# A change to a kernel

A Trainium2 kernel in raw Bass. Each change is traced through the code before it is run; then its result is given, and at the end why.

## The inputs

From the reference program:

~~~python
D_MODEL = 1024
BATCH = 1
SEQ = 1024
DEPTH = 1
DEC_BATCH = 8
DEC_SEQ = 1
PAST_LEN = 2048
PAGE_SIZE = 128
A_HEADS = 8
A_KV_HEADS = 2
A_HEAD_DIM = 64
A_GROUP = A_HEADS // A_KV_HEADS
WINDOW = 128
N_BUCKETS = 32
MAX_DISTANCE = 128
A_Q_COLS = A_HEADS * A_HEAD_DIM
A_KV_COLS = A_KV_HEADS * A_HEAD_DIM
POOL_WINDOWS = (2, 4, 8, 16)
POOL_GROUPS = 4
POOL_GROUP_W = 128
POOL_W = POOL_GROUPS * POOL_GROUP_W
POOL_BUF = 15
C_HEADS = 4
C_HEAD_DIM = 128
C_W = C_HEADS * C_HEAD_DIM
C_CHUNK = 128
N_BRANCH = 3
IN_COLS = A_Q_COLS + 2 * A_KV_COLS + POOL_W + 4 * C_W + 2 * C_HEADS + N_BRANCH * D_MODEL
PEER_HEADS = 8
PEER_DK = 256
N_KEYS = 128
N_EXPERTS = N_KEYS * N_KEYS
PEER_TOPK = 16
PEER_BLOCK = 256
EPS = 1e-6
kernel_name = "hybrid_swa_pool_mlstm_peer_step"
~~~

The reference program's inputs, by name, type and shape:

~~~text
x_prompt: float32 [1, 1024, 1024]
x_sample: float32 [8, 1, 1024]
cache_k: float32 [1, 8, 128, 2, 64]
cache_v: float32 [1, 8, 128, 2, 64]
state_pool: float32 [1, 8, 15, 512]
state_mlstm_c: float32 [1, 8, 4, 128, 128]
state_mlstm_n: float32 [1, 8, 4, 128]
state_mlstm_m: float32 [1, 8, 4]
rel_bias: float32 [32, 8]
norm1_g: float32 [1, 1024]
w_in: float32 [1, 1024, 6408]
q_norm_g: float32 [1, 64]
k_norm_g: float32 [1, 64]
attn_sink: float32 [1, 8]
w_pool: float32 [1, 4, 128, 128]
pool_scale: float32 [1, 512]
b_igate: float32 [1, 4]
b_fgate: float32 [1, 4]
h_norm_g: float32 [1, 128]
w_br_a: float32 [1, 512, 1024]
w_br_b: float32 [1, 512, 1024]
w_br_c: float32 [1, 512, 1024]
w_out: float32 [1, 1024, 1024]
norm2_g: float32 [1, 1024]
peer_wq: float32 [1, 1024, 2048]
peer_k1: float32 [1, 128, 128]
peer_k2: float32 [1, 128, 128]
peer_u: float32 [1, 16384, 1024]
peer_v: float32 [1, 16384, 1024]
~~~

## The kernel

This version passes the check below. Parts that the changes do not touch are left out, as marked.

~~~python
import math
from contextlib import ExitStack
import numpy as np
import concourse.bass as bass
from concourse import mybir
F32, U32 = mybir.dt.float32, mybir.dt.uint32
ALU, ACT, AX = mybir.AluOpType, mybir.ActivationFunctionType, mybir.AxisListType
P = 128
D = 1024
KC = D // P
SEQ, NS = 1024, 8
PASSES = 4
TOK = SEQ // PASSES
NT = TOK // P
# ... lines 15 to 19 left out
CH, CD = 4, 128
CD1 = CD + 1
PH, PK = 8, 16
# ... lines 23 to 27 left out
ZC = 210
NZ = 16
ZW = ZC * NZ
OC = 128
NO = D // OC
# ... lines 33 to 38 stand in the diff
R_QK, R_HN, R_GB, R_SINK = 0, 640, 768, 776
# ... lines 40 to 43 left out
pooled_ready hist_done qk_tr pin_tr cq_tr ck_tr cs_mm arow_mm S_mm scores_mm bcast_mm inter_mm ST_tr intra_mm
state_mm PT_tr PV_mm pooly_mm yaT_tr""".split()
# ... lines 46 to 52 stand in the diff
        self.order, self.n = order, len(order)
    def step(self, name):
        return 1 if name in self.order else 0
    def at(self, name, rounds=0):
        return self.n * rounds + self.order.index(name) + 1
# ... lines 58 to 63 left out
SMP = {"p": Steps("c_tr", "b_xtr", "b_tr", "a_bmm", "a_qtr", "a_ktr", "b_mm", "c_bc", "a_smm", "a_str", "c_hmm",
    "a_ptr", "a_pv", "sample_s", "xb_mm"),
       "a": Steps("m_sig", "c_T", "b_T", "a_kT", "c_e", "c_ln", "c_x", "a_s", "a_es", "a_p", "c_hr", "a_ya", "t_sel",
# ... lines 67 to 75 stand in the diff
}
def build(nc, x_prompt, x_sample, cache_k, cache_v, state_pool, st_c, st_n, st_m, rel, relr, consts, rows, cols,
# ... lines 78 to 80 left out
    scr_qk = nc.dram_tensor("scr_qk", [NS, 2, CH * CD], F32).ap()
# ... lines 82 to 85 left out
    with ctx:
# ... lines 87 to 92 left out
        ps = ctx.enter_context(nc.psum_tensor("ps", [P, 8, 512], F32))
# ... lines 94 to 109 left out
        dgs = sb("dgs", [P, RING, P])
        xx = sb("xx", [P, 2 * D])
# ... lines 112 to 119 left out
        yT = sb("yT", [P, 12, TOK])
        arena = sb("arena", [P, NT * ZW + 2048 + RING * 2 * D])
        R = sb("R", [P, 4 * D])
# ... lines 123 to 131 left out
        bias = arena[:, NT * ZW:NT * ZW + 2048]
        ring = arena[:, NT * ZW + 2048:NT * ZW + 2048 + RING * 2 * D].rearrange("p (r n) -> p r n", r=RING)
# ... lines 134 to 156 left out
        scratch = yT[:, 2:12, :].rearrange("p k n -> p (k n)")
        ssb, srep = (scratch[:, i * 2 * NT * P:(i + 1) * 2 * NT * P].rearrange("p (k t n) -> p k t n", k=2, t=NT) for i in range(2))
# ... lines 159 to 168 stand in the diff
        psum_s, pool_s_in = X[:, 620:652].rearrange("p (c n) -> p c n", c=4), X[:, 652:684].rearrange("p (c n) -> p c n", c=4)
        vT, coT, bc = X[:, 684:716], X[:, 716:748], X[:, 748:876].rearrange("p (k m) -> p k m", k=4)
        q32, k32, n32, t32 = (X[0:NP, 876 + P * i:876 + P * (i + 1)] for i in range(4))
# ... lines 172 to 174 left out
        cq, num, num2, hh, hq, hms_s, hinv_s, hr_s, us = (X[:, 1548 + 32 * i:1580 + 32 * i] for i in range(9))
# ... lines 176 to 191 left out
            return (P, NT) if p < PASSES else (NS, 1)
# ... lines 193 to 198 stand in the diff
            sp.dma_start(spool[0:NS * HIST, :], state_pool.rearrange("n r c -> (n r) c")).then_inc(s["b_n"], 16)
            sp.dma_start(relrep, relr).then_inc(s["c_load"], 16)
            sp.dma_start(sbuck, consts[0:32, C_SBUCK:C_ALL]).then_inc(s["c_load"], 16)
            sp.dma_start(misc, sinkcol).then_inc(s["c_load"], 16)
            sp.dma_start(selT, selmat[:, 0:NS]).then_inc(s["c_load"], 16)
# ... lines 204 to 210 stand in the diff
            sp.dma_start(pool_s[:, HIST - 1, :], zs[:, PIN0:PIN0 + 512]).then_inc(s["outs"], 16)
            sp.wait_ge(s["c_scr"], 32)
# ... lines 213 to 221 stand in the diff
            sp.wait_ge(s["kscr"], 64)
            sp.dma_start(Ks, k_s.rearrange("n k c -> k n c")).then_inc(s["k_load"], 16)
            sp.dma_start(Vs, v_s.rearrange("n k c -> k n c")).then_inc(s["k_load"], 16)
            sp.wait_ge(s["smp_v"], SMP["v"].at("c_mt"))
# ... lines 226 to 233 stand in the diff
            for h in range(CH):
                tr(ps[:, 0, h * NS:(h + 1) * NS], zs[:, CV0 + h * CD1:CV0 + h * CD1 + CD], id8)
# ... lines 236 to 240 left out
            last.then_inc(s["smp_p"], SMP["p"].step("b_xtr"))
            pe.wait_ge(s["b_n"], 16)
# ... lines 243 to 249 stand in the diff
                last = tr(ps[:, 4, j * NS:(j + 1) * NS], zs[:, j * P:(j + 1) * P], id8)
            last.then_inc(s["smp_p"], SMP["p"].step("a_qtr"))
            pe.wait_ge(s["k_load"], 32)
# ... lines 253 to 284 left out
        def sample_scalar(act):
# ... lines 286 to 313 left out
            f(yT[:, 0:4, 0:NS], ps[:, 4, 0:32].rearrange("p (n j) -> p j n", j=AG), ACT.Copy).then_inc(s["smp_a"], SMP["a"].step("a_ya"))
        def sample_vector(dve):
            v = nc.vector
            n = PASSES + 1
            scale = float(CD) ** -0.5
            dve.wait_ge(s["evac_a"], NT * NZ * PASSES + 4 + NZ)
            sq = R[0:NS, 0:640]
            v.tensor_tensor(sq, zs[:, 0:640], zs[:, 0:640], ALU.mult).then_inc(s["smp_v"], SMP["v"].step("q_sq_ready"))
            dve.wait_ge(s["smp_v"], SMP["v"].at("q_sq_ready"))
            v.tensor_reduce(ss40[0:NS, 0:10], sq.rearrange("p (h d) -> p h d", d=AD), AX.X, ALU.add).then_inc(s["smp_v"], SMP["v"].step("q_ss_ready"))
            dve.wait_ge(s["smp_v"], SMP["v"].at("q_ss_ready"))
            v.tensor_scalar(ms40[0:NS, 0:10], ss40[0:NS, 0:10], 1.0 / AD, EPS, ALU.mult, ALU.add).then_inc(s["smp_v"], SMP["v"].step("q_ms40"))
# ... lines 326 to 329 left out
            v.tensor_tensor(zq, zq, r40[0:NS, 0:10].unsqueeze(2).broadcast_to([NS, 10, AD]), ALU.mult).then_inc(s["smp_v"], SMP["v"].step("q_qk_scaled"))
# ... lines 331 to 333 left out
            for c, w in enumerate(POOLW):
                last = v.tensor_reduce(psum_s[:, c, :], full[:, c, :, 16 - w:16], AX.X, ALU.add)
            last.then_inc(s["smp_v"], SMP["v"].step("b_s1"))
            dve.wait_ge(s["smp_v"], SMP["v"].at("b_s1"))
# ... lines 338 to 345 stand in the diff
            v.tensor_scalar(c1[:, 6:7], c1[:, 1:2], 0.0, None, ALU.min).then_inc(s["smp_v"], SMP["v"].step("c_lf0"))
            v.tensor_tensor(t32, q32, k32, ALU.mult).then_inc(s["smp_v"], SMP["v"].step("c_qk"))
            dve.wait_ge(s["smp_v"], SMP["v"].at("c_qk"))
            v.tensor_reduce(c1[:, 16:17], t32, AX.X, ALU.add).then_inc(s["smp_v"], SMP["v"].step("c_qk1"))
            dve.wait_ge(s["smp_v"], SMP["v"].at("c_qk1"))
            v.tensor_tensor(t32, q32, n32, ALU.mult).then_inc(s["smp_v"], SMP["v"].step("c_nq"))
            dve.wait_ge(s["smp_v"], SMP["v"].at("c_nq"))
            v.tensor_reduce(c1[:, 17:18], t32, AX.X, ALU.add).then_inc(s["smp_v"], SMP["v"].step("c_nq1"))
            dve.wait_ge(s["smp_a"], SMP["a"].at("c_ln"))
            dve.wait_ge(s["smp_v"], SMP["v"].at("c_lf0"))
            v.tensor_tensor(c1[:, 7:8], c1[:, 6:7], c1[:, 5:6], ALU.subtract).then_inc(s["smp_v"], SMP["v"].step("c_lf"))
            dve.wait_ge(s["smp_v"], SMP["v"].at("c_lf"))
            v.tensor_tensor(c1[:, 18:19], c1[:, 7:8], c1[:, 2:3], ALU.add).then_inc(s["smp_v"], SMP["v"].step("c_i"))
            dve.wait_ge(s["smp_v"], SMP["v"].at("c_i"))
            v.tensor_tensor(c1[:, 8:9], c1[:, 18:19], c1[:, 0:1], ALU.max).then_inc(s["smp_v"], SMP["v"].step("c_mt"))
# ... lines 361 to 363 left out
            v.tensor_scalar(c1[:, 11:12], c1[:, 8:9], -1.0, None, ALU.mult).then_inc(s["smp_v"], SMP["v"].step("c_d"))
            dve.wait_ge(s["smp_a"], SMP["a"].at("c_x"))
            v.tensor_copy(c1[:, 19:20], c1[:, 12:13])
            v.tensor_scalar(c1[:, 20:21], c1[:, 13:14], scale, None, ALU.mult).then_inc(s["smp_v"], SMP["v"].step("c_S"))
            dve.wait_ge(s["smp_v"], SMP["v"].at("c_S"))
            dve.wait_ge(s["smp_v"], SMP["v"].at("c_nq1"))
            v.tensor_tensor(c1[:, 21:22], c1[:, 20:21], c1[:, 16:17], ALU.mult).then_inc(s["smp_v"], SMP["v"].step("c_den0"))
            dve.wait_ge(s["smp_v"], SMP["v"].at("c_den0"))
            v.scalar_tensor_tensor(c1[:, 23:24], c1[:, 17:18], c1[:, 19:20], c1[:, 21:22], ALU.mult, ALU.add).then_inc(s["smp_v"], SMP["v"].step("c_den1"))
            dve.wait_ge(s["smp_v"], SMP["v"].at("c_den1"))
            v.scalar_tensor_tensor(c1[:, 25:26], c1[:, 23:24], -1.0, c1[:, 23:24], ALU.mult, ALU.max).then_inc(s["smp_v"], SMP["v"].step("c_denabs"))
            dve.wait_ge(s["smp_v"], SMP["v"].at("c_denabs"))
            v.tensor_tensor(c1[:, 24:25], c1[:, 25:26], c1[:, 14:15], ALU.max).then_inc(s["smp_v"], SMP["v"].step("c_den2"))
# ... lines 377 to 381 left out
            v.tensor_scalar(t32, k32, c1[:, 20:21], None, ALU.mult).then_inc(s["smp_v"], SMP["v"].step("c_nn1"))
            dve.wait_ge(s["smp_v"], SMP["v"].at("c_nn1"))
            v.scalar_tensor_tensor(n32, n32, c1[:, 19:20], t32, ALU.mult, ALU.add).then_inc(s["smp_v"], SMP["v"].step("c_nn2"))
            dve.wait_ge(s["smp_p"], SMP["p"].at("a_qtr"))
# ... lines 386 to 398 stand in the diff
            dve.wait_ge(s["smp_v"], SMP["v"].at("a_b"))
            v.scalar_tensor_tensor(Ls, ps[0:64, 4, 0:P], float(AD) ** -0.5, bias_s, ALU.mult, ALU.add).then_inc(s["smp_v"], SMP["v"].step("a_l"))
            dve.wait_ge(s["smp_v"], SMP["v"].at("a_l"))
            v.tensor_reduce(am, Ls, AX.X, ALU.max).then_inc(s["smp_v"], SMP["v"].step("a_m1"))
            dve.wait_ge(s["smp_v"], SMP["v"].at("a_m1"))
            v.tensor_tensor(amx, am, misc[:, 0:1], ALU.max).then_inc(s["smp_v"], SMP["v"].step("a_m2"))
            dve.wait_ge(s["smp_v"], SMP["v"].at("a_m2"))
# ... lines 406 to 413 stand in the diff
            v.tensor_tensor(num, num, num2, ALU.add).then_inc(s["smp_v"], SMP["v"].step("c_n2"))
            dve.wait_ge(s["smp_v"], SMP["v"].at("c_n2"))
# ... lines 416 to 422 stand in the diff
            dve.wait_ge(s["smp_v"], SMP["v"].at("a_den"))
            v.reciprocal(ard, adn).then_inc(s["smp_v"], SMP["v"].step("a_rd"))
            dve.wait_ge(s["smp_v"], SMP["v"].at("a_rd"))
            v.tensor_scalar(Ls, Ls, ard, None, ALU.mult).then_inc(s["smp_v"], SMP["v"].step("a_pn"))
            dve.wait_ge(s["smp_p"], SMP["p"].at("c_hmm"))
            v.tensor_scalar(hms_s, ps[:, 5, 0:NP], 1.0 / CD, EPS, ALU.mult, ALU.add).then_inc(s["smp_v"], SMP["v"].step("c_hms"))
# ... lines 429 to 431 left out
            v.tensor_copy(PTs, ps[:, 6, 0:64]).then_inc(s["smp_v"], SMP["v"].step("a_PT"))
            dve.wait_ge(s["smp_a"], SMP["a"].at("c_hr"))
            v.tensor_tensor(hh, hh, hr_s, ALU.mult).then_inc(s["smp_v"], SMP["v"].step("c_hy"))
            dve.wait_ge(s["smp_v"], SMP["v"].at("c_hy"))
            dve.wait_ge(s["smp_a"], SMP["a"].at("m_sig"))
# ... lines 437 to 448 stand in the diff
            pe.wait_ge(s["q_evac"], 2 * PH * (PASSES + 1) + 2)
# ... lines 450 to 461 left out
        def sample_experts_scalar(act):
            f = nc.scalar.activation
            act.wait_ge(s["smp_p"], SMP["p"].at("sample_s"))
            f(ssb[0:64, :, 0, :], ps[0:64, 2:4, 0:NKEY], ACT.Copy).then_inc(s["smp_a"], SMP["a"].step("t_sel"))
            act.wait_ge(s["esub"], PH * PASSES + 1)
# ... lines 467 to 472 stand in the diff
                k = 2 * j % 8
                f(gel[0:64, k:k + 2], dots[0:64, k:k + 2], ACT.Gelu).then_inc(s["gelud"], 1)
        def sample_experts_vector(dve, topk):
# ... lines 476 to 494 left out
            dve.wait_ge(s["slot_free"], BASE + PK + RING)
            v.tensor_tensor(xin[0:NS, 0, :].rearrange("p (q n) -> p q n", q=2), xin[0:NS, 0, :].rearrange("p (q n) -> p q n", q=2),
# ... lines 497 to 504 stand in the diff
                                             bass.IndirectOffsetOnAxis(ap=eidx[0:64, 0, j:j + 1], axis=0)).then_inc(got[j % RING], 16)
        @block.sync
        def _(sp):
            def at(t, off, ap):
                return bass.AP(tensor=t.tensor, offset=off, ap=ap)
# ... lines 510 to 535 left out
            def load_tile(g, t):
                n = g * NT + t
                sp.wait_ge(s["scr_out"], 32 * (g + 1))
                if n:
                    sp.wait_ge(s["y_out"], 16 * n)
                sp.dma_start(xcur, xs_scr[g][:, t, :]).then_inc(s["cur_in"], 16)
                sp.dma_start(xres, x2_scr[g][:, t, :]).then_inc(s["cur_in"], 16)
            def store_tile(g, t):
                sp.wait_ge(s["y_final"], g * NT + t + 2)
                sp.dma_start(y_p[g][:, t, :], xres).then_inc(s["y_out"], 16)
            for p in range(PASSES + 1):
                tiles = tokens(p)[1]
                if p < PASSES:
                    if p:
# ... lines 550 to 562 stand in the diff
# ... lines 563 to 571 left out
                if p == PASSES - 1:
# ... lines 573 to 576 left out
                    sp.dma_start(pool_p, z[P - HIST:P, last, PIN0:PIN0 + 512]).then_inc(s["outs"], 16)
                    sp.wait_ge(s["state_out_sb"], 1)
# ... lines 579 to 586 stand in the diff
                gain(1, 2 * p + 1)
                if p < PASSES:
                    sp.wait_ge(s["xs_ready"], norms(p, 1, NT - 1) + 1)
# ... lines 590 to 607 stand in the diff
            mm = nc.tensor.matmul
# ... lines 609 to 625 left out
            def project(p):
                rows_, tiles = tokens(p)
                with pe.Fori(0, NZ // 2) as i:
                    for k in range(2):
                        pe.wait_ge(w_in[k], 16 * (p * UNITS // 2 + 1) + 16 * i)
                        wv = wbuf[:, k, :].rearrange("p (c n) -> p c n", c=KC)
                        for t in range(tiles):
                            pe.wait_ge(s["evac_a"], NT * NZ * p + 4 - 2 * tiles + t + 1 + k * tiles + 2 * tiles * i)
                            for c in range(KC):
# ... lines 635 to 641 stand in the diff
# ... lines 642 to 745 left out
            def merge(p):
                rows_, tiles = tokens(p)
                tok = rows_ * tiles
                with pe.Fori(0, KC // 2) as i:
                    for k in range(6):
# ... lines 751 to 758 left out
                        for c in range(4):
# ... lines 760 to 767 stand in the diff
                with pe.Fori(0, NO // 2) as i:
# ... lines 769 to 779 left out
            def find(p):
                rows_, tiles = tokens(p)
                tok = rows_ * tiles
                with pe.Fori(0, PH) as h:
# ... lines 784 to 791 left out
                    if p < PASSES:
                        for k in range(2):
                            pe.wait_ge(s["q_evac"], 2 * PH * p + 2 + k + 1 + 2 * h)
                            pe.wait_ge(s["s_evac"], 2 * PH * p + k + 1 + 2 * h)
                            for t in range(NT):
# ... lines 797 to 818 stand in the diff
                    experts_begin(p - 1, 0)
                project(p)
                branches(p)
                if p:
                    experts_begin(p - 1, 1)
                merge(p)
# ... lines 825 to 844 stand in the diff
            f = nc.scalar.activation
            def norm(p, which):
# ... lines 847 to 862 left out
            def project(p):
                rows_, tiles = tokens(p)
                with act.Fori(0, NZ // 2) as i:
                    for k in range(2):
                        for t in range(tiles):
# ... lines 868 to 874 stand in the diff
# ... lines 875 to 926 left out
            def merge(p):
                rows_, tiles = tokens(p)
                tok = rows_ * tiles
                with act.Fori(0, KC // 2) as i:
                    for k in range(6):
                        b = k % 3
# ... lines 933 to 940 stand in the diff
                with act.Fori(0, PH) as h:
# ... lines 942 to 948 left out
                    if p < PASSES:
                        act.wait_ge(s["idx1"], PH * p + 1 + h)
# ... lines 951 to 963 stand in the diff
                norm(p, 0)
                project(p)
                branches(p)
# ... lines 967 to 975 stand in the diff
# ... lines 976 to 981 left out
        def _(dve):
# ... lines 983 to 993 left out
            def norm(p, which):
# ... lines 995 to 997 left out
                v.tensor_scalar(ms4[0:rows_, 0:tiles], ssq[0:rows_, 0:tiles], 1.0 / D, EPS, ALU.mult, ALU.add).then_inc(s["ms_ready"], 1)
                dve.wait_ge(s["ms_ready"], n)
# ... lines 1000 to 1006 stand in the diff
                                           ALU.mult, ALU.mult).then_inc(s["xs_ready"], 1)
            def branches(p):
                n = p + 1
                dve.wait_ge(s["evac_a"], NT * NZ * n + 4)
                sq = R[:, 0:NT * 640].rearrange("p (t n) -> p t n", t=NT)
# ... lines 1012 to 1163 left out
            def merge(p):
                rows_, tiles = tokens(p)
                tok = rows_ * tiles
                if p < PASSES:
# ... lines 1168 to 1173 stand in the diff
                        n = 3 * KC * p + k
# ... lines 1175 to 1191 stand in the diff
                    for k in range(2):
# ... lines 1193 to 1297 left out
            def experts_begin(g, t):
                n = g * NT + t
                dve.wait_ge(s["gate_ready"], PH * (g + 1) + 1)
                if n:
                    dve.wait_ge(s["diagd"], n * P)
# ... lines 1303 to 1311 stand in the diff
                    if j % 2 == 1:
                        dve.wait_ge(s["gelud"], base // 2 + j // 2 + 1 + RING // 2 * b)
                        dve.wait_ge(s["slot_free"], base + j + 1 + RING * b)
                        for q in (j - 1, j):
                            v.tensor_scalar(dgs[:, q, :], ident, gel[:, q:q + 1], gcur[:, bass.ds(RING * b + q, 1)],
                                            ALU.mult, ALU.mult).then_inc(s["diagd"], 1)
            def experts_end(g, t):
                n = g * NT + t
                dve.wait_ge(s["slot_free"], RING + P * (n + 1))
                v.tensor_copy(xres, psf[:, 0:D]).then_inc(s["y_final"], 1)
            for p in range(PASSES):
# ... lines 1323 to 1334 left out
                if p:
                    dve.wait_ge(s["ecur_ready"], NT * p)
# ... lines 1337 to 1353 stand in the diff
            for n in STEPS:
# ... lines 1355 to 1368 left out
            def branches(p):
                with pool.Fori(0, NT) as t:
                    here, before = p * NT + 2 + t, p * NT + 1 + t
                    pool.wait_ge(s["pinT_ready"], here)
                    g.tensor_tensor(pA[:, :, 2:144], pinT[:, :, 2:144], pinT[:, :, 1:143], ALU.add).then_inc(s["pool_p"], pooling.step("sum2"))
                    pool.wait_ge(s["pool_p"], pooling.at("sum2", p * NT) + pooling.n * t)
                    g.tensor_tensor(pB[:, 1:4, 4:144], pA[:, 1:4, 4:144], pA[:, 1:4, 2:142], ALU.add).then_inc(s["pool_p"], pooling.step("sum4"))
                    pool.wait_ge(s["pool_p"], pooling.at("sum4", p * NT) + pooling.n * t)
                    g.tensor_tensor(pA[:, 2:4, 8:144], pB[:, 2:4, 8:144], pB[:, 2:4, 4:140], ALU.add).then_inc(s["pool_p"], pooling.step("sum8"))
                    pool.wait_ge(s["pool_p"], pooling.at("sum8", p * NT) + pooling.n * t)
                    g.tensor_tensor(pB[:, 3:4, 16:144], pA[:, 3:4, 16:144], pA[:, 3:4, 8:136], ALU.add).then_inc(s["pool_p"], pooling.step("sum16"))
                    pool.wait_ge(s["pool_p"], pooling.at("sum16", p * NT) + pooling.n * t)
                    g.tensor_tensor(pA[:, 0:4:2, 16:144], pA[:, 0:4:2, 16:144], tab[:, 0:4:2, :], ALU.mult)
                    g.tensor_tensor(pB[:, 1:4:2, 16:144], pB[:, 1:4:2, 16:144], tab[:, 1:4:2, :], ALU.mult).then_inc(s["pool_p"], pooling.step("scaled"))
                    pool.wait_ge(s["pool_p"], pooling.at("scaled", p * NT) + pooling.n * t)
                    pool.wait_ge(s["pin_tr"], here)
                    po = pcs[:, 0:512].rearrange("p (c n) -> p c n", c=4)
                    g.tensor_tensor(po[:, 0:4:2, :], pA[:, 0:4:2, 16:144], pinT[:, 0:4:2, 16:144], ALU.subtract)
                    g.tensor_tensor(po[:, 1:4:2, :], pB[:, 1:4:2, 16:144], pinT[:, 1:4:2, 16:144], ALU.subtract).then_inc(s["pooled_ready"], 1)
                    hold(pool, s["pooled_ready"], here)
                    g.tensor_copy(tab[:, :, 0:16], tab[:, :, 16:32])
                    g.tensor_copy(pinT[:, :, 1:16], pinT[:, :, 129:144]).then_inc(s["hist_done"], 1)
                    pool.wait_ge(s["hist_done"], here)
                    hold(pool, s["scores_mm"], here)
                    g.tensor_copy(kTr[:, 0:P], kTr[:, P:2 * P]).then_inc(s["kT_shift"], 1)
                    hold(pool, s["PV_mm"], here)
                    g.tensor_copy(vprev[:, :], z[:, t, V0:V0 + P]).then_inc(s["v_shift"], 1)
            def experts_begin(n):
                pool.wait_ge(s["gate_ready"], PH * (n // NT + 1) + 1)
                if n:
                    pool.wait_ge(s["idx_slot"], PH * n)
                g.tensor_copy(ecur[:, :], eidx[:, n % NT, :]).then_inc(s["ecur_ready"], 1)
                pool.wait_ge(s["ecur_ready"], n + 1)
            def experts_gather(n, i, first, last):
                for q in range(first, last):
# ... lines 1404 to 1408 left out
                    g.indirect_dma_start(ring[:, q % RING, :], None, uv,
                                         bass.IndirectOffsetOnAxis(ap=islot[:, q:q + 1], axis=0)).then_inc(got[q % RING], 16)
            def experts_tile(n):
# ... lines 1412 to 1431 stand in the diff
           w_br_a, w_br_b, w_br_c, w_out, norm2_g, peer_wq, peer_k1, peer_k2, peer_u, peer_v):
# ... lines 1433 to 1462 left out
    aq, ak, av, pin, cq, ck, cv, ci, cf, co, ga, gb, gc = np.split(w1, pts[:-1], axis=1)
# ... lines 1464 to 1500 left out
    outs = {
        "y_p": (PASSES, P, NT, D), "y_s": (NS, D), "k_p": (P, P), "v_p": (P, P), "pool_p": (HIST, 512), "c_p": (CH, CD, CD),
        "n_p": (CH, CD), "m_p": (1, CH), "k_s": (NS, W, P), "v_s": (NS, W, P), "pool_s": (NS, HIST, 512),
        "c_s": (CD, NS * CH, CD), "n_s": (NS * CH, CD), "m_s": (NS * CH, 1),
    }
# ... lines 1506 to 1517 left out
~~~

## The check

Each version is built for the chip and then run in the instruction-level simulator with its race detector on. The run must end, and the outputs must be finite and agree with the reference within bounds. A version can fail by a data race, a semaphore race, a deadlock, NaN or inf, wrong values, a read of memory that it has not written, or a refusal by the build. The simulator fills memory that was never written with NaN and refuses most reads of bytes that still belong to an earlier tile.

## Change 1, to the kernel above

~~~diff
--- before.py
+++ after.py
@@ -33,6 +33,7 @@
 UNITS = NZ + 3 * KC + NO + 2 * PH
 RING = 8
 BLOCKS = P // RING
+SHARE = [(0, 2), (2, 4), (4, 8)]
 C_ID, C_TRI, C_MASK, C_LAST, C_IOTA, C_CNT, C_BUCK, C_SBUCK = 0, 128, 256, 384, 512, 528, 592, 976
 C_KEEP = 592
 C_ALL = 1104
@@ -46,7 +47,7 @@
 OTHERS = """setup scratch_w scr_out cur_in gcur_ready ecur_ready bias_in g_in x_in ssq ms_ready inv_ready rstd_ready xs_ready xs_tr xT_ready z_mm ones_set
 inv40 r40 qkn absf expf lnf lf_ready co_sig hinv hr16 hy3 hyT_tr ycT_done gate_mm br_mm sig_done prod o_mm
 kq_mm esub eexp idx_slot gelud diagd y_out init_v init_p buck_mm buck_sb state_out_tr state_out_sb
-outs w_in0 w_in1 state_stored state_c_stored b_n c_load c_load2 c_scr k_load kscr smp_a smp_p smp_v
+outs w_in0 w_in1 state_stored state_c_stored b_n c_load c_load2 c_round0 c_round1 c_scr k_load kscr smp_a smp_p smp_v
 stats_v topk_v pool_p""".split()
 class Steps:
     def __init__(self, *order):
@@ -67,9 +68,9 @@
     "t_xb"),
        "v": Steps("q_sq_ready", "q_ss_ready", "q_ms40", "q_qk_scaled", "b_s1", "b_p", "c_m0", "c_abs", "c_lf0", "c_qk", "c_qk1", "c_nq", "c_nq1", "c_lf", "c_i", "c_mt",
     "c_d", "c_S", "c_den0", "c_den1", "c_denabs", "c_den2", "c_rd", "c_dg", "c_nn1", "c_nn2", "a_qT", "a_b",
-    "c_cq", "b_y", "c_cqr", "c_bcs", "a_l", "a_m1", "a_m2", "a_m3", "c_n1", "c_n2", "c_h", "c_h2",
-    "c_u", "a_den", "a_rd", "a_pn", "c_hms", "c_hinv", "a_PT", "c_hy", "c_hy2", "c_y", "c_t1",
-    "c_t2", "c_cn")}
+    "b_y", "c_bcs", "a_l", "a_m1", "a_m2", "a_m3", "c_u",
+    *(f"{step}{r}" for r in range(4) for step in ("c_cq", "c_t1", "c_t2", "c_cqr", "c_cn")), "c_n1", "c_n2", "c_h", "c_h2",
+    "a_den", "a_rd", "a_pn", "c_hms", "c_hinv", "a_PT", "c_hy", "c_hy2", "c_y")}
 PRIMED = {
     "evac_a": 4, "x2_done": 32, "slot_free": RING, "gated": 3, "merged": 1,
     "q_evac": 2, "s_evac": 2, "s_mm": 2, "idx1": 1, "y_final": 1, "tile_v": tile.n, "dotted": 1, "gate_ready": 1,
@@ -159,10 +160,13 @@
         cand, crep = (scratch[:, 4 * NT * P + i * NT * 256:4 * NT * P + (i + 1) * NT * 256] for i in range(2))
         zs = arena[0:NS, 0:ZW]
         NP = NS * CH
-        qb, kb, Cs = (arena[:, ZW + 4096 * i:ZW + 4096 * (i + 1)].rearrange("p (m d) -> p m d", m=NP) for i in range(3))
+        ROUNDS, RP = 4, NP // 4
+        rounds = [[a[:, RP * CD * i:RP * CD * (i + 1)].rearrange("p (m d) -> p m d", m=RP) for i in range(3)]
+                  for a in (R, arena[:, ZW:2 * ZW])]
+        Rv = R[:, 3 * RP * CD:4 * RP * CD].rearrange("p (m d) -> p m d", m=RP)
         Ks, Vs, KTs = (T[:, NS * P * i:NS * P * (i + 1)].rearrange("p (n d) -> p n d", n=NS) for i in range(3))
         spool, full = xin[:, 1, 0:512], xin[:, 1, 512:1024].rearrange("p (c n r) -> p c n r", c=4, n=NS)
-        X = xx
+        X = bias
         relrep, sbuck, misc = X[0:32, 0:64], X[0:32, 64:192], X[0:64, 192:196]
         qTn, Sn, bias_s, Ls, PTs = X[:, 196:228], X[:, 228:292], X[0:64, 292:420], X[0:64, 420:548], X[:, 548:612]
         am, amx, anm, asd, aes, ars, adn, ard = (X[0:64, 612 + i:613 + i] for i in range(8))
@@ -193,6 +197,15 @@
         def norms(p, which, t):
             return p * 2 * NT + which * NT + t if p < PASSES else 2 * PASSES * NT + which
         def sample_loads(sp, at):
+            def load_c(r):
+                if r >= 2:
+                    sp.wait_ge(s["state_c_stored"], 16 * (r - 1))
+                sp.dma_start(rounds[r % 2][2], st_c[:, RP * r:RP * (r + 1), :]).then_inc(s[f"c_round{r % 2}"], 16)
+            def load_qk(r):
+                for i in range(2):
+                    sp.dma_start(rounds[r % 2][i].rearrange("p (n h) d -> p n (h d)", h=CH),
+                                 at(scr_qk, r * (NS // ROUNDS) * 2 * CH * CD + i * CH * CD, [[0, P], [2 * CH * CD, NS // ROUNDS], [1, CH * CD]])
+                                 ).then_inc(s[f"c_round{r % 2}"], 16)
             sp.dma_start(k_s[:, 0:W - 1, :], cache_k[:, 1:W, :]).then_inc(s["kscr"], 16)
             sp.dma_start(v_s[:, 0:W - 1, :], cache_v[:, 1:W, :]).then_inc(s["kscr"], 16)
             sp.dma_start(pool_s[:, 0:HIST - 1, :], state_pool[:, 1:HIST, :]).then_inc(s["outs"], 16)
@@ -204,7 +217,8 @@
             sp.dma_start(sel, selmat[0:NS, NS:NS + 64]).then_inc(s["c_load"], 16)
             sp.dma_start(n32, st_n).then_inc(s["c_load"], 16)
             sp.dma_start(c1[:, 2:3], st_m).then_inc(s["c_load"], 16)
-            sp.dma_start(Cs, st_c).then_inc(s["c_load"], 16)
+            load_c(0)
+            load_c(1)
             sp.wait_ge(s["evac_a"], NT * NZ * PASSES + 4 + NZ)
             sp.dma_start(scr_qk, zs[:, CQ0:CQ0 + 1024].rearrange("n (k m) -> n k m", k=2)).then_inc(s["c_scr"], 16)
             sp.dma_start(scr_g.rearrange("k n h -> n k h"), zs[:, G0:G0 + 8].rearrange("n (k h) -> n k h", k=2)).then_inc(s["c_scr"], 16)
@@ -213,9 +227,8 @@
             sp.dma_start(g32, scr_g.rearrange("k n h -> (n h) k"), allow_slow_non_contiguous=True).then_inc(s["c_load2"], 16)
             for i, t in enumerate((q32, k32)):
                 sp.dma_start(t, at(scr_qk, i * CH * CD, [[2 * CH * CD, NS], [CD, CH], [1, CD]])).then_inc(s["c_load2"], 16)
-            for i, t in enumerate((qb, kb)):
-                sp.dma_start(t.rearrange("p (n h) d -> p n (h d)", n=NS), at(scr_qk, i * CH * CD, [[0, P], [2 * CH * CD, NS], [1, CH * CD]])
-                             ).then_inc(s["c_load2"], 16)
+            load_qk(0)
+            load_qk(1)
             sp.wait_ge(s["qkn"], PASSES + 1)
             sp.dma_start(k_s[:, W - 1, :], zs[:, 512:640]).then_inc(s["kscr"], 16)
             sp.dma_start(v_s[:, W - 1, :], zs[:, V0:V0 + P]).then_inc(s["kscr"], 16)
@@ -226,8 +239,12 @@
             sp.dma_start(m_s, c1[:, 8:9]).then_inc(s["outs"], 16)
             sp.wait_ge(s["smp_v"], SMP["v"].at("c_nn2"))
             sp.dma_start(n_s, n32).then_inc(s["outs"], 16)
-            sp.wait_ge(s["smp_v"], SMP["v"].at("c_cn"))
-            sp.dma_start(c_s, Cs).then_inc(s["state_c_stored"], 16)
+            for r in range(ROUNDS):
+                sp.wait_ge(s["smp_v"], SMP["v"].at(f"c_cn{r}"))
+                sp.dma_start(c_s[:, RP * r:RP * (r + 1), :], rounds[r % 2][2]).then_inc(s["state_c_stored"], 16)
+                if r + 2 < ROUNDS:
+                    load_c(r + 2)
+                    load_qk(r + 2)
         def sample_tensor(pe):
             mm, tr = nc.tensor.matmul, nc.tensor.transpose
             id8 = ident[0:NS, 0:NS]
@@ -243,7 +260,7 @@
             for c in range(4):
                 last = tr(ps[:, 2, c * P:c * P + NS * HIST], spool[0:NS * HIST, c * P:(c + 1) * P], ident[0:NS * HIST, 0:NS * HIST])
             last.then_inc(s["smp_p"], SMP["p"].step("b_tr"))
-            pe.wait_ge(s["c_load"], 16 * 8)
+            pe.wait_ge(s["c_load"], 16 * 7)
             mm(ps[0:64, 3, 0:P], relrep, sbuck, start=True, stop=True).then_inc(s["smp_p"], SMP["p"].step("a_bmm"))
             pe.wait_ge(s["qkn"], PASSES + 1)
             for j in range(4):
@@ -338,8 +355,8 @@
             for c, w in enumerate(POOLW):
                 last = v.scalar_tensor_tensor(pool_s_in[:, c, :], psum_s[:, c, :], 1.0 / w, full[:, c, :, HIST], ALU.mult, ALU.subtract)
             last.then_inc(s["smp_v"], SMP["v"].step("b_p"))
-            dve.wait_ge(s["c_load"], 16 * 8)
-            dve.wait_ge(s["c_load2"], 16 * 5)
+            dve.wait_ge(s["c_load"], 16 * 7)
+            dve.wait_ge(s["c_load2"], 16 * 3)
             v.tensor_tensor(c1[:, 0:2], g32, misc[0:NP, 1:3], ALU.add).then_inc(s["smp_v"], SMP["v"].step("c_m0"))
             dve.wait_ge(s["smp_v"], SMP["v"].at("c_m0"))
             v.scalar_tensor_tensor(c1[:, 3:4], c1[:, 1:2], -1.0, c1[:, 1:2], ALU.mult, ALU.max).then_inc(s["smp_v"], SMP["v"].step("c_abs"))
@@ -386,13 +403,9 @@
             v.tensor_copy(qTn.rearrange("p (n j) -> p j n", j=AG), ps[:, 4, 0:32].rearrange("p (j n) -> p j n", j=AG)).then_inc(s["smp_v"], SMP["v"].step("a_qT"))
             dve.wait_ge(s["smp_p"], SMP["p"].at("a_bmm"))
             v.tensor_copy(bias_s, ps[0:64, 3, 0:P]).then_inc(s["smp_v"], SMP["v"].step("a_b"))
-            Rv = R[:, :].rearrange("p (m d) -> p m d", m=NP)
-            v.tensor_tensor(Rv, Cs, qb, ALU.mult).then_inc(s["smp_v"], SMP["v"].step("c_cq"))
             dve.wait_ge(s["smp_p"], SMP["p"].at("b_mm"))
             v.tensor_tensor(yT[:, 4:8, 0:NS], ps[:, 7, 0:32].rearrange("p (c n) -> p c n", c=4), col[:, 0:4].unsqueeze(2).broadcast_to([P, 4, NS]),
                             ALU.mult).then_inc(s["smp_v"], SMP["v"].step("b_y"))
-            dve.wait_ge(s["smp_v"], SMP["v"].at("c_cq"))
-            v.tensor_reduce(cq, Rv, AX.X, ALU.add).then_inc(s["smp_v"], SMP["v"].step("c_cqr"))
             dve.wait_ge(s["smp_p"], SMP["p"].at("c_bc"))
             v.tensor_copy(bc, ps[:, 0, 0:P].rearrange("p (k m) -> p k m", k=4)).then_inc(s["smp_v"], SMP["v"].step("c_bcs"))
             dve.wait_ge(s["smp_p"], SMP["p"].at("a_str"))
@@ -406,8 +419,23 @@
             v.tensor_scalar(anm, amx, -1.0, None, ALU.mult)
             v.tensor_tensor(asd, misc[:, 0:1], amx, ALU.subtract).then_inc(s["smp_v"], SMP["v"].step("a_m3"))
             dve.wait_ge(s["smp_v"], SMP["v"].at("c_bcs"))
-            dve.wait_ge(s["smp_v"], SMP["v"].at("c_cqr"))
             dve.wait_ge(s["smp_a"], SMP["a"].at("c_T"))
+            v.tensor_tensor(us, vT, bc[:, 1, :], ALU.mult).then_inc(s["smp_v"], SMP["v"].step("c_u"))
+            dve.wait_ge(s["smp_v"], SMP["v"].at("c_u"))
+            for r in range(ROUNDS):
+                qb, kb, Cs = rounds[r % 2]
+                m = slice(RP * r, RP * (r + 1))
+                dve.wait_ge(s[f"c_round{r % 2}"], 16 * 3 * (r // 2 + 1))
+                if r:
+                    dve.wait_ge(s["smp_v"], SMP["v"].at(f"c_cqr{r - 1}"))
+                v.tensor_tensor(Rv, Cs, qb, ALU.mult).then_inc(s["smp_v"], SMP["v"].step(f"c_cq{r}"))
+                v.tensor_tensor(kb, kb, us[:, m].unsqueeze(2).broadcast_to([P, RP, CD]), ALU.mult).then_inc(s["smp_v"], SMP["v"].step(f"c_t1{r}"))
+                dve.wait_ge(s["smp_v"], SMP["v"].at(f"c_cq{r}"))
+                v.tensor_tensor(Cs, Cs, bc[:, 0, m].unsqueeze(2).broadcast_to([P, RP, CD]), ALU.mult).then_inc(s["smp_v"], SMP["v"].step(f"c_t2{r}"))
+                v.tensor_reduce(cq[:, m], Rv, AX.X, ALU.add).then_inc(s["smp_v"], SMP["v"].step(f"c_cqr{r}"))
+                dve.wait_ge(s["smp_v"], SMP["v"].at(f"c_t2{r}"))
+                v.tensor_tensor(Cs, Cs, kb, ALU.add).then_inc(s["smp_v"], SMP["v"].step(f"c_cn{r}"))
+            dve.wait_ge(s["smp_v"], SMP["v"].at(f"c_cqr{ROUNDS - 1}"))
             v.tensor_tensor(num, cq, bc[:, 0, :], ALU.mult)
             v.tensor_tensor(num2, vT, bc[:, 2, :], ALU.mult).then_inc(s["smp_v"], SMP["v"].step("c_n1"))
             dve.wait_ge(s["smp_v"], SMP["v"].at("c_n1"))
@@ -416,7 +444,6 @@
             v.tensor_tensor(hh, num, bc[:, 3, :], ALU.mult).then_inc(s["smp_v"], SMP["v"].step("c_h"))
             dve.wait_ge(s["smp_v"], SMP["v"].at("c_h"))
             v.tensor_tensor(hq, hh, hh, ALU.mult).then_inc(s["smp_v"], SMP["v"].step("c_h2"))
-            v.tensor_tensor(us, vT, bc[:, 1, :], ALU.mult).then_inc(s["smp_v"], SMP["v"].step("c_u"))
             dve.wait_ge(s["smp_a"], SMP["a"].at("a_es"))
             dve.wait_ge(s["smp_a"], SMP["a"].at("a_p"))
             v.tensor_tensor(adn, ars, aes, ALU.add).then_inc(s["smp_v"], SMP["v"].step("a_den"))
@@ -437,12 +464,6 @@
             v.scalar_tensor_tensor(hq, hh, col[:, 4:5], coT, ALU.mult, ALU.mult).then_inc(s["smp_v"], SMP["v"].step("c_hy2"))
             dve.wait_ge(s["smp_v"], SMP["v"].at("c_hy2"))
             v.tensor_copy(yT[:, 8:12, 0:NS], hq.rearrange("p (n h) -> p h n", h=CH)).then_inc(s["smp_v"], SMP["v"].step("c_y"))
-            dve.wait_ge(s["smp_v"], SMP["v"].at("c_u"))
-            v.tensor_tensor(kb, kb, us.unsqueeze(2).broadcast_to([P, NP, CD]), ALU.mult).then_inc(s["smp_v"], SMP["v"].step("c_t1"))
-            v.tensor_tensor(Cs, Cs, bc[:, 0, :].unsqueeze(2).broadcast_to([P, NP, CD]), ALU.mult).then_inc(s["smp_v"], SMP["v"].step("c_t2"))
-            dve.wait_ge(s["smp_v"], SMP["v"].at("c_t1"))
-            dve.wait_ge(s["smp_v"], SMP["v"].at("c_t2"))
-            v.tensor_tensor(Cs, Cs, kb, ALU.add).then_inc(s["smp_v"], SMP["v"].step("c_cn"))
         BASE = PASSES * NT * P
         def sample_experts_tensor(pe):
             mm = nc.tensor.matmul
@@ -467,6 +488,7 @@
             f(ew[0:64, 0:16], ew[0:64, 0:16], ACT.Exp).then_inc(s["eexp"], 1)
             act.wait_ge(s["smp_p"], SMP["p"].at("xb_mm"))
             act.wait_ge(s["gate_ready"], PH * PASSES + 2)
+            act.wait_ge(s["y_final"], NT * PASSES + 1)
             f(xcur[0:64, :].rearrange("p (q n) -> p q n", q=2), ps[0:64, 4:6, :], ACT.Copy).then_inc(s["smp_a"], SMP["a"].step("t_xb"))
             for j in range(PK // 2):
                 act.wait_ge(s["dotted"], BASE + 2 * j + 3)
@@ -497,8 +519,6 @@
                             ps[0:NS, 0:2, :], ALU.add).then_inc(s["y_final"], 1)
         def sample_gpsimd(pool):
             pool.wait_ge(s["gate_ready"], PH * PASSES + 2)
-            pool.wait_ge(s["smp_v"], SMP["v"].at("c_cn"))
-            pool.wait_ge(s["state_c_stored"], 16)
             for j in range(PK):
                 pool.wait_ge(s["slot_free"], BASE + j + 1)
                 nc.gpsimd.indirect_dma_start(ring[0:64, j % RING, :], None, uv,
@@ -550,13 +570,13 @@
                         sp.wait_ge(s["scr_out"], 32 * p)
                     sp.dma_start(xin[:, :, :], x_prompt[p]).then_inc(s["x_in"], 16)
                 else:
-                    sp.wait_ge(s["y_out"], 16 * NT * p)
+                    sp.wait_ge(s["scr_out"], 32 * p)
                     sp.dma_start(xin[0:NS, 0, :], x_sample).then_inc(s["x_in"], 16)
                 gain(0, 2 * p)
-                if 0 < p < PASSES:
+                if p:
                     load_tile(p - 1, 0)
                 weights(w_z, (KC, ZC), NZ, s["z_mm"], NT * NZ * p, tiles)
-                if 0 < p < PASSES:
+                if p:
                     store_tile(p - 1, 0)
                 if p < PASSES:
                     if p == 0:
@@ -579,8 +599,9 @@
                     sp.dma_start(c_p.rearrange("h e d -> e h d"), T[:, 0:512].rearrange("p (h d) -> p h d", h=CH)).then_inc(s["state_stored"], 16)
                     sp.dma_start(n_p.rearrange("h d -> d h"), CT[:, :, CD], allow_slow_non_contiguous=True).then_inc(s["outs"], 16)
                     sp.dma_start(m_p, mprev[0:1, :]).then_inc(s["outs"], 16)
-                if 0 < p < PASSES:
-                    sp.wait_ge(s["pooled_ready"], NT * (p + 1) + 1)
+                if p:
+                    if p < PASSES:
+                        sp.wait_ge(s["pooled_ready"], NT * (p + 1) + 1)
                     load_tile(p - 1, 1)
                 weights(w_merge, (12, P), 3 * KC, s["br_mm"], 3 * KC * p, 1)
                 weights(w_o, (KC, OC), NO, s["o_mm"], NT * NO * p, tiles)
@@ -590,18 +611,14 @@
                     sp.dma_start(xs_scr[p], xs).then_inc(s["scr_out"], 16)
                     sp.dma_start(x2_scr[p], xin[:, :, :]).then_inc(s["scr_out"], 16)
                 weights(w_q, (KC, P), 2 * PH, s["kq_mm"], 2 * PH * p, 1)
-                if 0 < p < PASSES:
+                if p:
                     store_tile(p - 1, 1)
-                if p == PASSES - 1:
-                    for t in range(NT):
-                        load_tile(p, t)
-                        store_tile(p, t)
                 if p == PASSES:
                     sp.wait_ge(s["y_final"], p * NT + 2)
                     sp.dma_start(y_s, xin[0:NS, 0, :]).then_inc(s["y_out"], 16)
             sp.wait_ge(s["outs"], 16 * 9)
             sp.wait_ge(s["state_stored"], 16)
-            sp.wait_ge(s["state_c_stored"], 16)
+            sp.wait_ge(s["state_c_stored"], 16 * 4)
             sp.wait_ge(s["y_out"], 16 * (NT * PASSES + 1))
         @block.tensor
         def _(pe):
@@ -635,7 +652,7 @@
                                 last = mm(ps[0:rows_, 2 + 2 * k + t, 0:ZC], xT[:, c, t * P:t * P + rows_], wv[:, c, :],
                                           start=(c == 0), stop=(c == KC - 1))
                             last.then_inc(s["z_mm"], 1)
-                        if 0 < p < PASSES:
+                        if p:
                             experts_block(p - 1, 0, 2 * i + k)
             def branches(p):
                 pe.wait_ge(s["evac_a"], NT * NZ * (p + 1) + 4)
@@ -760,8 +777,8 @@
                             last = mm(ps[:, 3 + 2 * b, 0:tok], wv[:, 8 + c, :], yT[:, 4 * b + c, 0:tok],
                                       start=(c == 0), stop=(c == 3))
                         last.then_inc(s["br_mm"], 1)
-                        if k % 3 == 2 and 0 < p < PASSES:
-                            experts_block(p - 1, 1, 2 * i + k // 3)
+                        if p:
+                            experts_block(p - 1, 1, 2 * i + k // 3, *SHARE[b])
             def output(p):
                 rows_, tiles = tokens(p)
                 pe.wait_ge(s["merged"], KC * (p + 1) + 1)
@@ -797,22 +814,22 @@
                                 last = mm(ps[:, 4 + k, t * P:(t + 1) * P], yT[:, k, t * P:(t + 1) * P], keys[:, k, :],
                                           start=True, stop=True)
                             last.then_inc(s["s_mm"], 1)
-                        if p:
-                            experts_block(p - 1, 1, BLOCKS // 2 + h)
+                    if p:
+                        experts_block(p - 1, 1, BLOCKS // 2 + h)
             def experts_begin(g, t):
                 n = g * NT + t
                 pe.wait_ge(s["cur_in"], 32 * (n + 1))
                 pe.wait_ge(s["y_final"], n + 1)
                 for q in range(2):
                     mm(ps[:, q, :], ident, xres[:, q * 512:(q + 1) * 512], start=True, stop=True)
-            def experts_block(g, t, b):
+            def experts_block(g, t, b, first=0, last=RING):
                 base = (g * NT + t) * P
-                for j in range(RING):
+                for j in range(first, last):
                     pe.wait_ge(s["diagd"], base + j + 1 + RING * b)
                     for q in range(2):
-                        last = mm(ps[:, q, :], dgs[:, j, :], ring[:, j, D + q * 512:D + (q + 1) * 512],
+                        done = mm(ps[:, q, :], dgs[:, j, :], ring[:, j, D + q * 512:D + (q + 1) * 512],
                                   start=False, stop=False, skip_group_check=True)
-                    last.then_inc(s["slot_free"], 1)
+                    done.then_inc(s["slot_free"], 1)
             for p in range(PASSES):
                 norm(p, 0)
                 if p:
@@ -825,20 +842,19 @@
                 output(p)
                 norm(p, 1)
                 find(p)
-            for t in range(NT):
-                experts_begin(PASSES - 1, t)
-                with pe.Fori(0, BLOCKS) as b:
-                    experts_block(PASSES - 1, t, b)
-            pe.wait_ge(s["y_final"], PASSES * NT + 1)
             p = PASSES
             norm(p, 0)
+            experts_begin(p - 1, 0)
             project(p)
             pe.wait_ge(s["evac_a"], NT * NZ * p + 4 + NZ)
+            pe.wait_ge(s["y_final"], NT * (p - 1) + 2)
             sample_tensor(pe)
+            experts_begin(p - 1, 1)
             merge(p)
             output(p)
             norm(p, 1)
             find(p)
+            pe.wait_ge(s["y_final"], NT * p + 1)
             sample_experts_tensor(pe)
         @block.scalar
         def _(act):
@@ -868,7 +884,7 @@
                             act.wait_ge(s["z_mm"], NT * NZ * p + k * tiles + t + 1 + 2 * tiles * i)
                             f(z[0:rows_, t, bass.ds(2 * ZC * i + k * ZC, ZC)], ps[0:rows_, 2 + 2 * k + t, 0:ZC], ACT.Copy
                               ).then_inc(s["evac_a"], 1)
-                        if 0 < p < PASSES:
+                        if p:
                             experts_block(p - 1, 0, 2 * i + k)
             def branches(p):
                 act.wait_ge(s["inv40"], p + 1)
@@ -933,8 +949,8 @@
                         act.wait_ge(s["gate_mm"], 3 * KC * p + k + 1 + 6 * i)
                         act.wait_ge(s["merged"], KC * p + k // 3 + 1 + 2 * i)
                         f(sgs[:, b, 0:tok], ps[:, 2 + 2 * b, 0:tok], ACT.Sigmoid).then_inc(s["sig_done"], 1)
-                        if k % 3 == 2 and 0 < p < PASSES:
-                            experts_block(p - 1, 1, 2 * i + k // 3)
+                        if p:
+                            experts_block(p - 1, 1, 2 * i + k // 3, *SHARE[b])
             def find(p):
                 rows_, tiles = tokens(p)
                 tok = rows_ * tiles
@@ -951,13 +967,14 @@
                         for k in range(2):
                             act.wait_ge(s["s_mm"], 2 * PH * p + k + 3 + 2 * h)
                             f(ssb[:, k, :, :], ps[:, 4 + k, 0:TOK].rearrange("p (t n) -> p t n", t=NT), ACT.Copy).then_inc(s["s_evac"], 1)
-                        if p:
-                            experts_block(p - 1, 1, BLOCKS // 2 + h)
+                    if p:
+                        experts_block(p - 1, 1, BLOCKS // 2 + h)
+                    if p < PASSES:
                         act.wait_ge(s["esub"], PH * p + 1 + h)
                         f(ew[:, 0:NT * PK], ew[:, 0:NT * PK], ACT.Exp).then_inc(s["eexp"], 1)
-            def experts_block(g, t, b):
+            def experts_block(g, t, b, first=0, last=RING):
                 base = (g * NT + t) * P
-                for j in range(0, RING, 2):
+                for j in range(first, last, 2):
                     act.wait_ge(s["dotted"], base + j + 3 + RING * b)
                     f(gel[:, j:j + 2], dots[:, j:j + 2], ACT.Gelu).then_inc(s["gelud"], 1)
             for p in range(PASSES):
@@ -967,9 +984,6 @@
                 merge(p)
                 norm(p, 1)
                 find(p)
-            for t in range(NT):
-                with act.Fori(0, BLOCKS) as b:
-                    experts_block(PASSES - 1, t, b)
             p = PASSES
             norm(p, 0)
             project(p)
@@ -1000,7 +1014,7 @@
                 v.reciprocal(inv4[0:rows_, 0:tiles], ms4[0:rows_, 0:tiles]).then_inc(s["inv_ready"], 1)
                 dve.wait_ge(s["rstd_ready"], n)
                 dve.wait_ge(s["g_in"], 16 * n)
-                if 0 < p < PASSES and which == 0:
+                if p and which == 0:
                     dve.wait_ge(s["scr_out"], 32 * p)
                 for t in range(tiles):
                     v.scalar_tensor_tensor(xs[0:rows_, t, :], xin[0:rows_, t, :], rstd[0:rows_, t:t + 1], grow[0:rows_, :],
@@ -1168,6 +1182,8 @@
                     dve.wait_ge(s["ycT_done"], NT * (p + 1))
                 if p == PASSES - 1:
                     dve.wait_ge(s["state_stored"], 16)
+                if p == PASSES:
+                    dve.wait_ge(s["state_c_stored"], 16 * 4)
                 with dve.Fori(0, KC // 2) as i:
                     for k in range(6):
                         b = k % 3
@@ -1175,17 +1191,16 @@
                         dve.wait_ge(s["sig_done"], n + 1 + 6 * i)
                         dve.wait_ge(s["br_mm"], n + 1 + 6 * i)
                         v.tensor_tensor(sgs[:, b, 0:tok], sgs[:, b, 0:tok], ps[:, 3 + 2 * b, 0:tok], ALU.mult).then_inc(s["gated"], 1)
-                        if b == 0:
-                            continue
-                        dve.wait_ge(s["gated"], n + 4 + 6 * i)
+                        if b:
+                            dve.wait_ge(s["gated"], n + 4 + 6 * i)
                         if b == 1:
                             v.tensor_tensor(pr[:, 0:tok], sgs[:, 0, 0:tok], sgs[:, 1, 0:tok], ALU.add).then_inc(s["prod"], 1)
-                        else:
+                        if b == 2:
                             dve.wait_ge(s["prod"], KC * p + k // 3 + 1 + 2 * i)
                             v.tensor_tensor(mT[:, bass.ds(2 * i + k // 3, 1), 0:tok].rearrange("p a n -> p (a n)"), pr[:, 0:tok], sgs[:, 2, 0:tok], ALU.add
                                             ).then_inc(s["merged"], 1)
-                            if 0 < p < PASSES:
-                                experts_block(p - 1, 1, 2 * i + k // 3)
+                        if p:
+                            experts_block(p - 1, 1, 2 * i + k // 3, *SHARE[b])
             def output(p):
                 rows_, tiles = tokens(p)
                 with dve.Fori(0, NO // 2) as i:
@@ -1303,9 +1318,9 @@
                 v.tensor_copy(gcur[:, :], gates[:, t, :]).then_inc(s["gcur_ready"], 1)
                 dve.wait_ge(s["gcur_ready"], n + 1)
                 dve.wait_ge(s["cur_in"], 32 * (n + 1))
-            def experts_block(g, t, b):
+            def experts_block(g, t, b, first=0, last=RING):
                 base = (g * NT + t) * P
-                for j in range(RING):
+                for j in range(first, last):
                     dve.wait_ge(got[j], 16 * (base // RING + 1) + 16 * b)
                     v.tensor_tensor_reduce(ring[:, j, 0:D], ring[:, j, 0:D], xcur, 1.0, 0.0, ALU.mult, ALU.add,
                                            dots[:, j:j + 1]).then_inc(s["dotted"], 1)
@@ -1337,17 +1352,21 @@
                 find(p)
                 if p:
                     experts_end(p - 1, 1)
-            for t in range(NT):
-                experts_begin(PASSES - 1, t)
-                with dve.Fori(0, BLOCKS) as b:
-                    experts_block(PASSES - 1, t, b)
-                experts_end(PASSES - 1, t)
             p = PASSES
             norm(p, 0)
+            experts_begin(p - 1, 0)
+            with dve.Fori(0, BLOCKS) as b:
+                experts_block(p - 1, 0, b)
+            experts_end(p - 1, 0)
             sample_vector(dve)
+            experts_begin(p - 1, 1)
             merge(p)
             output(p)
             norm(p, 1)
+            with dve.Fori(0, PH) as h:
+                experts_block(p - 1, 1, BLOCKS // 2 + h)
+            experts_end(p - 1, 1)
+            dve.wait_ge(s["ecur_ready"], NT * p)
             sample_experts_vector(dve, topk)
         @block.gpsimd
         def _(pool):
@@ -1412,20 +1431,20 @@
                 experts_begin(n)
                 with pool.Fori(0, PH // 2) as i:
                     experts_gather(n, i, 0, 2 * PK)
-            for p in range(PASSES):
+            for p in range(PASSES + 1):
                 if p:
                     experts_tile(NT * (p - 1))
                     n = NT * (p - 1) + 1
                     experts_begin(n)
                     experts_gather(n, 0, 0, RING)
-                    pool.wait_ge(s["y_out"], 16 * n)
-                branches(p)
+                if p < PASSES:
+                    if p:
+                        pool.wait_ge(s["y_out"], 16 * n)
+                    branches(p)
                 if p:
                     experts_gather(n, 0, RING, 2 * PK)
                     with pool.Fori(1, PH // 2) as i:
                         experts_gather(n, i, 0, 2 * PK)
-            for t in range(NT):
-                experts_tile(NT * (PASSES - 1) + t)
             sample_gpsimd(pool)
 def kernel(x_prompt, x_sample, cache_k, cache_v, state_pool, state_mlstm_c, state_mlstm_n, state_mlstm_m, rel_bias,
            norm1_g, w_in, q_norm_g, k_norm_g, attn_sink, w_pool, pool_scale, b_igate, b_fgate, h_norm_g,
~~~

### Trace

1. The diff in order.
- `SHARE` gives slot ranges (0,2), (2,4), (4,8).
- Semaphores `c_round0` and `c_round1` are added.
- `SMP["v"]` is reordered, with five steps for each of four rounds.
- `qb, kb, Cs` leave `arena[ZW:]` for `rounds[0]` in `R[:, 0:3072]` and `rounds[1]` in `arena[:, ZW:ZW+3072]`. `Rv` becomes `R[:, 3072:4096]`.
- `X` moves from `xx` to `bias`.
- SP gains `load_c` and `load_qk`, and stores C by rounds. `c_load` waits fall from 8 to 7 and `c_load2` from 5 to 3.
- DVE computes the C update in rounds before `c_n1`.
- `t_xb` gains a `y_final` wait. `sample_gpsimd` loses its `c_cn` and store waits.
- Pass 3's expert tiles (n = 6, 7) move into the sample pass on every engine. Blocks are split over `SHARE`. `merge` waits for `state_c_stored` 64, and so does SP at the end.

2. Sizes. ZW = 210*16 = 3360, RP = 8, RP*CD = 1024. `rounds[1]` uses 3072 of 3360 columns in z's second tile, clear of `zs` at columns 0 to 3359. `bias` has 2048 columns; the last printed X slice ends at 1548+288 = 1836. The lines that may place further slices are left out. Ring starts at 8768, so neither round buffer touches it, which accounts for the waits dropped from `sample_gpsimd`.

3. Step counts. DVE issues `a_m3`, `c_u`, then `c_cq r`, `c_t1 r`, `c_t2 r`, `c_cqr r`, `c_cn r`, then `c_n1`, `c_n2`, `c_h`, `c_h2`, `a_den`. The `Steps` tuple has the same order. `b_y`, `c_bcs`, `a_l` also agree. No wait names a removed step in the printed code.

4. Load counts. The `c_load` DMAs are relrep, sbuck, misc, selT, sel, n32 and c1: seven, matching `16 * 7`. `c_load2` has g32, q32, k32: three. Each round brings one C, one q and one k DMA, so 48 for rounds 0 and 1, 96 for 2 and 3. Can round 2's increments help meet the first 48? `load_c(2)` is issued after `c_cn0`, which DVE reaches after its wait for 48. No mixing.

5. Reuse within the rounds. Round 0: `Cs` is stored after `c_cn0`; `load_c(2)` waits `state_c_stored` 16, and only store 0 has been issued. `load_c(3)` waits 32 after store 1. `load_qk(2)` overwrites round 0's q and k; `c_cq0` was waited before `c_t20`, and `c_cn0`, the last reader of `kb`, was waited by SP. `Rv` in round 1 is rewritten after the wait on `c_cqr0`. These are ordered.

6. First use of the R half. Who else holds `R[:, 0:1024]` when `load_qk(0)` writes it? `sample_vector` opens with `sq = R[0:NS, 0:640]`, then `v.tensor_tensor(sq, zs[:, 0:640], ...)` and a `tensor_reduce` that reads `sq` up to `q_ss_ready`. `rounds[0][0]` is `R[:, 0:1024]`, all 128 partitions. The two cover the same bytes on partitions 0 to 7, columns 0 to 639.

7. Is there an order between them? On SP the sequence is: `wait_ge(evac_a, NT*NZ*PASSES + 4 + NZ)`, the scr_qk and scr_g DMAs, `pool_s`, `wait_ge(c_scr, 32)`, the g32, q32 and k32 DMAs, `load_qk(0)`. `c_scr` is raised only by the two DMAs that read `zs`. The first wait after `load_qk` that speaks for DVE's work is `qkn` at PASSES+1, and it stands behind both `load_qk` calls. DVE, before `sq`, waits only for the same `evac_a` value; it never waits for `c_round0` there. So `sq`'s write, its read and the DMA write are unordered in both directions.

8. Could `store_tile(3, 0)` close it? That wait is `y_final` 3*2+0+2 = 8, raised by `experts_end(p - 1, 0)`. DVE issues `sq` after `experts_end`, so this orders earlier DVE work ahead of SP and says nothing about `sq`. In the old text qb lived in arena and between `sq` and `Rv` R was touched only by DVE, where `sq`'s last read was waited before `Rv`; the change makes R a DMA target. If DVE is late, squares replace q on eight partitions; if the DMA is early, the norm sum is spoiled. On a usual schedule the two scratch round trips (about 2 µs each by the Trainium skill's DMA page) let `sq` finish first, so values may come out right, but time is not an order.

9. C loads. `load_c(0)` writes `R[:, 2048:3072]` after `y_final` 8. DVE's earlier uses of R precede that increment in program order, with the intermediate results consumed. Uses by other engines sit in left-out lines. `load_c(1)` and `load_qk(1)` write z's second tile, from which the `pool_p` DMA reads columns at PIN0, raising only `outs`; no printed wait on `outs` precedes. The value of PIN0 and the lines between are left out, so this stays a secondary suspicion.

10. Deadlock check on the moved tiles. PE waits `y_final` 8 before `sample_tensor`; `y_final` is primed at 1, and experts_end for n = 6 makes it 8. DVE runs tile 6's 16 blocks between `norm` and `sample_vector`; PE and ACT run them inside `project`, `2*i+k` from 0 to 15. SP's `store_tile(3,0)` follows the w_z weights, so nothing circles. Tile 7: SP `load_tile(3,1)` comes after `sample_loads`, which needs `c_cn3`; DVE waits `cur_in` 256 only after `sample_vector`. `merge` needs `state_c_stored` 64, issued already.

11. PSUM banks 0 and 1. Can PE's `experts_begin(3, 1)` overwrite bank 0 before DVE reads `bc`? PE waits `cur_in` 256, raised after SP saw `c_cn3`, which follows `c_bcs` and the `c_T` wait. Closed by that chain.

12. Share split. For b = 0, 1, 2 the slots 0-1, 2-3, 4-7 are done by DVE, ACT and PE alike; trips i = 0 to 3 give blocks 0 to 7, and `find` (on DVE in the sample pass, its own `Fori(0, PH)` loop) gives 8 to 15. `t_xb` rewrites `xcur` after `y_final` 9, so tile 7 is finished with it.

13. Weighing. Slot counts, semaphores, banks and waits mostly hold. The fault met first is the pair in step 7: a DVE write and read of `R[0:8, 0:640]` against the SP DMA of qb round 0, with no wait between. It is unordered on every schedule, so the race detector should report it before any value comparison. The `pool_p` source overlap is weaker and of the same kind. The forecast is a data race.

Verdict before the run: it fails with a data race (chance of passing: 12 in 100).

### Result

The version failed with a data race.

~~~text
RaceCondition: Single-core race (core 0)
WRITE(R) without proper synchronization with prior op READ(R) which is DVE instruction #4960, but this WRITE is only synchronized with DVE instructions through #4958. The current op is SDMA packets on HWDGE queue of SP (qSPDynamicHW) engines 0,1,2,3,4,5,6,7,8,9,10,11,12,13,14,15 (#349 on engine 0).
Prior Instruction I-8981 : DVE TensorReduce wait:S[smp_v]>=1 out=[dt.float32@T_set+3220:[[3724, 8], [1, 10]]] in=[dt.float32@R_set:[[4096, 8], [64, 10], [1, 64]]] op=AluOpType.add axis=AxisListType.X  update:S[smp_v]++1
Current Instruction I-708 :  SP DMACopy out=[dt.float32@R_set:[[4096, 128], [512, 2], [1, 512]]] in=[dt.float32@scr_qk_set:[[0, 128], [1024, 2], [1, 512]]] queue=qSPDynamicHW mode=Copy oob_is_err=True cce_op=AluOpType.bypass single_packet=False ant_dge_precooked=True  update:S[c_round0]+=16
~~~

## Why change 1 failed

Another version passed the same check. Against the failing version:

~~~diff
--- before.py
+++ after.py
@@ -334,7 +334,7 @@
             n = PASSES + 1
             scale = float(CD) ** -0.5
             dve.wait_ge(s["evac_a"], NT * NZ * PASSES + 4 + NZ)
-            sq = R[0:NS, 0:640]
+            sq = yT[0:NS, 0:3, :].rearrange("p a n -> p (a n)")[:, 0:640]
             v.tensor_tensor(sq, zs[:, 0:640], zs[:, 0:640], ALU.mult).then_inc(s["smp_v"], SMP["v"].step("q_sq_ready"))
             dve.wait_ge(s["smp_v"], SMP["v"].at("q_sq_ready"))
             v.tensor_reduce(ss40[0:NS, 0:10], sq.rearrange("p (h d) -> p h d", d=AD), AX.X, ALU.add).then_inc(s["smp_v"], SMP["v"].step("q_ss_ready"))
~~~

The SP queue overwrites a buffer that DVE is still using. `sample_vector` starts with `sq = R[0:NS, 0:640]`, squares into it and reduces it. The change also makes `R[:, 0:1024]` the q buffer of round 0, and `load_qk(0)` fills it by DMA.

SP reaches that DMA after the `evac_a` wait and `sp.wait_ge(s["c_scr"], 32)`. `c_scr` is raised only by two DMAs that read `zs`. DVE waits for the same `evac_a` value before `sq`. Nothing on SP waits for `q_ss_ready` before the write. The message says this: the WRITE is synchronized with DVE through #4958, while the TensorReduce that reads R is #4960.

In the kernel before the change the same `sq` lines were safe. q went to arena, and DVE itself rewrote R in `Rv` after its wait for `q_ss_ready`.

The repair puts `sq` in `yT[0:NS, 0:3, :]`, 640 of 768 columns, so no `sq` access meets the DMA. That cures the pair.

The deciding rule is in the message and the code: a write issued by another engine needs a wait that covers the earlier read. The Trainium skill's architecture page says engines synchronize only through semaphores, so a chip has the same hazard: a late DVE would get a spoiled norm sum or leave squares in q. That outcome is not run; its timing may often be harmless.

The trace in hindsight. The forecast was right. Steps 6 and 7 decided it, with the right pair and the missing wait. One detail in step 8 is false: "the two scratch round trips (about 2 µs each" overstates the delay. Both scratch DMAs are issued before a single wait for `c_scr` at 32, so they overlap, and `load_qk(0)` waits for no second trip.

Step 9 rested on left-out lines for PIN0, for other users of R and for any wait after `pool_p`. Its `pool_p` suspicion is not confirmed: the passing version keeps the same `rounds[1]` placement and passed. That run also settles the doubts over slot counts, deadlock and X's space for the simulator.

To carry over. When a change makes a compute engine's scratch buffer a DMA target, list every earlier write and read of those bytes and find the semaphore by which the DMA's issuing queue waits for the last of them.
